# A change to a kernel

A Trainium2 kernel in Tile. Each change is traced through the code before it is run; then its result is given, and at the end why.

## The inputs

From the reference program:

~~~python
D_MODEL = 2048
BATCH = 1
SEQ = 256
DEPTH = 1
POOL_WIDTH = D_MODEL // 4
POOL_WINDOWS = (2, 4, 8, 16)
N_POOL_GROUPS = len(POOL_WINDOWS)
POOL_GROUP = POOL_WIDTH // N_POOL_GROUPS
RWKV_WIDTH = D_MODEL - POOL_WIDTH
HEAD_SIZE = 64
N_RWKV_HEADS = RWKV_WIDTH // HEAD_SIZE
DECAY_LORA = 64
AAA_LORA = 64
GATE_LORA = 224
RWKV_IN = 3 * RWKV_WIDTH + DECAY_LORA + AAA_LORA + GATE_LORA
IN_WIDTH = POOL_WIDTH + RWKV_IN
D_FF = 5632
MACARON_WEIGHT = 0.5
N_SUBLAYERS = 3
N_MOD = 3
NORM_EPS = 1e-6
LN_X_EPS = 1e-5 * HEAD_SIZE
kernel_name = 'hybrid_pool_rwkv7_macaron_block'
_drawn_inputs = setup_inputs
def setup_inputs(seed: int = 0) -> dict:
    key = jax.random.key(seed)
    ks = jax.random.split(key, 32)
    f32 = jnp.float32
    L, D = DEPTH, D_MODEL
    def nrm(k, shape, scale):
        return jax.random.normal(k, shape, f32) * scale
    return {
        'x': nrm(ks[0], (BATCH, SEQ, D), 1.0),
        'c': nrm(ks[1], (BATCH, D), 1.0),
        'w_ada': nrm(ks[2], (L, D, N_SUBLAYERS * N_MOD * D), 0.1 * D ** -0.5),
        'b_ada': nrm(ks[3], (L, N_SUBLAYERS * N_MOD * D), 0.02),
        'norm_pre': 1.0 + nrm(ks[4], (L, N_SUBLAYERS, D), 0.05),
        'norm_post': 1.0 + nrm(ks[5], (L, N_SUBLAYERS, D), 0.05),
        'ffn1_w_gate': nrm(ks[6], (L, D, D_FF), D ** -0.5),
        'ffn1_w_up': nrm(ks[7], (L, D, D_FF), D ** -0.5),
        'ffn1_w_down': nrm(ks[8], (L, D_FF, D), D_FF ** -0.5),
        'w_in': nrm(ks[9], (L, D, IN_WIDTH), D ** -0.5),
        'mu_shift': jax.random.uniform(ks[10], (L, RWKV_IN), f32, 0.0, 1.0),
        'pool_w': nrm(ks[11], (L, N_POOL_GROUPS, POOL_GROUP, POOL_GROUP), POOL_GROUP ** -0.5),
        'pool_scale': 1.0 + nrm(ks[12], (L, POOL_WIDTH), 0.1),
        'w0': jax.random.uniform(ks[13], (L, RWKV_WIDTH), f32, -6.0, 1.0),
        'w2': nrm(ks[14], (L, DECAY_LORA, RWKV_WIDTH), 0.1 * DECAY_LORA ** -0.5),
        'a0': nrm(ks[15], (L, RWKV_WIDTH), 0.1),
        'a2': nrm(ks[16], (L, AAA_LORA, RWKV_WIDTH), 0.5 * AAA_LORA ** -0.5),
        'g2': nrm(ks[17], (L, GATE_LORA, RWKV_WIDTH), GATE_LORA ** -0.5),
        'k_k': 0.85 + nrm(ks[18], (L, RWKV_WIDTH), 0.05),
        'k_a': 1.0 + nrm(ks[19], (L, RWKV_WIDTH), 0.05),
        'r_k': nrm(ks[20], (L, N_RWKV_HEADS, HEAD_SIZE), 0.1),
        'lnx_w': 1.0 + nrm(ks[21], (L, RWKV_WIDTH), 0.05),
        'lnx_b': nrm(ks[22], (L, RWKV_WIDTH), 0.02),
        'w_out': nrm(ks[23], (L, D, D), D ** -0.5),
        'ffn2_w_gate': nrm(ks[24], (L, D, D_FF), D ** -0.5),
        'ffn2_w_up': nrm(ks[25], (L, D, D_FF), D ** -0.5),
        'ffn2_w_down': nrm(ks[26], (L, D_FF, D), D_FF ** -0.5),
    }
def setup_inputs(seed=0):
    import zlib
    import numpy as np
    out = dict(_drawn_inputs(seed))
    spreads = {}
    factors = {'w2': 8.0, 'k_k': 2.977, 'lnx_b': 5.743}
    for name, (base, spread) in spreads.items():
        noise = np.random.default_rng([zlib.crc32(name.encode()), seed]).standard_normal(out[name].shape)
        drawn = base * np.exp(spread * noise) if base else spread * noise
        out[name] = jnp.asarray(drawn.astype(out[name].dtype))
    for name, factor in factors.items():
        out[name] = (out[name] * factor).astype(out[name].dtype)
    return out
~~~

## The kernel

This version passes the check below. Parts that the changes do not touch are left out, as marked.

~~~python
from contextlib import ExitStack
import numpy as np
import concourse.bacc as bacc
import concourse.bass as bass
import concourse.tile as tile
from concourse import mybir
from concourse.bass_utils import run_bass_kernel_spmd
F32 = mybir.dt.float32
F32R = mybir.dt.float32r
AF = mybir.ActivationFunctionType
ALU = mybir.AluOpType
PSUM = bass.MemoryType.PSUM
P = 128
T = 256
D = 2048
KD = D // P
DFF = 5632
EPS = 1e-6
LN_EPS = 1e-5 * 64
FF_GROUPS = (12, 12, 12, 8)
FF_OUTER = 6
# ... lines 22 to 28 left out
NC = T // C
B = 8
LEVEL0 = B.bit_length() - 1
LOG_DECAY = -float(np.exp(-0.5))
CONST_LAYOUT = (("ident", P), ("blocks", P), ("center", C), ("tri", P), ("gmask", P),
                ("lmask", 6 * C), ("eye", C), ("recip", 4 * 16),
                ("same", P), ("bmask", C // B), ("imask", B))
def constant_pack():
    p, f = np.arange(P)[:, None], np.arange(P)[None, :]
    q, j = p % C, np.arange(C)[None, :]
    same = (p // C == f // C).astype(np.float32)
    levels = []
    for i in range(6):
        s = 1 << i
        levels.append((q == j) | ((q // (2 * s) == j // (2 * s)) & (q % (2 * s) >= s) & (j % (2 * s) < s)))
    recip = np.concatenate([1.0 / np.minimum(np.arange(1, 17), w) for w in POOL_WINDOWS])
    parts = {
        "ident": p == f,
# ... lines 47 to 51 left out
        "eye": q == j,
        "recip": np.broadcast_to(recip, (P, 64)),
        "same": p // B == f // B,
        "bmask": q // B == np.arange(C // B)[None, :],
        "imask": q % B == np.arange(B)[None, :],
    }
    return np.ascontiguousarray(np.concatenate([parts[k].astype(np.float32) for k, _ in CONST_LAYOUT], 1))
class Block:
    def __init__(self, ctx, tc, I, out):
        self.ctx, self.tc, self.nc, self.I, self.out = ctx, tc, tc.nc, I, out
        pool = lambda name, bufs, **kw: ctx.enter_context(tc.tile_pool(name=name, bufs=bufs, **kw))
# ... lines 63 to 68 stand in the diff
        return f"{s}_{self.uid}"
    def tile(self, pool, shape, dt=F32, tag=None, **kw):
        return pool.tile(shape, dt, tag=tag, name=self.name(tag), **kw)
    def constants(self):
        nc, const = self.nc, self.const
        width = sum(w for _, w in CONST_LAYOUT)
        ct = self.tile(const, [P, width], tag="consts")
        nc.sync.dma_start(ct, self.I["consts"])
        at = 0
        for key, w in CONST_LAYOUT:
            setattr(self, key, ct[:, at:at + w])
            at += w
        self.ones = self.tile(const, [P, P], tag="ones")
        nc.vector.memset(self.ones, 1.0)
        self.eps = self.tile(const, [P, 1], tag="eps")
        nc.vector.memset(self.eps, EPS)
        self.ln_eps = self.tile(const, [P, 1], tag="ln_eps")
        nc.vector.memset(self.ln_eps, LN_EPS)
    def load_columns(self, groups):
# ... lines 88 to 90 left out
        for key, ap in groups:
            n = ap.shape[0] // P
            off = 0
            while off < n:
                take = min(n - off, P - used)
                cur.append((key, ap, off, take, used))
                used += take
                off += take
                if used == P:
                    sets.append((cur, used))
                    cur, used = [], 0
        if cur:
            sets.append((cur, used))
        with self.tc.tile_pool(name="psc", bufs=2, space=PSUM) as psc, \
                self.tc.tile_pool(name="stage", bufs=2) as stage:
            for si, (items, used) in enumerate(sets):
                st = self.tile(stage, [P, P], tag="stage")
                for key, ap, off, take, at in items:
                    nc.sync.dma_start(st[at:at + take, :],
                                      ap[off * P:(off + take) * P].rearrange("(n p) -> n p", p=P))
                ps = self.tile(psc, [P, P], tag="psc")
                nc.tensor.transpose(ps[:, :used], st[:used, :], self.ident[:used, :used])
                ct = self.tile(self.const, [P, P], tag=f"cols{si}")
                nc.vector.tensor_copy(ct[:, :used], ps[:, :used])
                for key, ap, off, take, at in items:
                    self.col.setdefault(key, []).append((off, take, ct, at))
                if any(it[0] == "a0" for it in items):
                    ng = self.tile(self.const, [P, P], tag=f"ng{si}")
                    nc.vector.tensor_scalar(ng[:, :used], ct[:, :used], -1.0, None, ALU.mult)
                    for key, ap, off, take, at in items:
                        self.col.setdefault("-" + key, []).append((off, take, ng, at))
# ... lines 122 to 127 left out
        for off, take, ct, at in self.col[key]:
# ... lines 129 to 132 left out
        for off, take, ct, at in self.col[key]:
# ... lines 134 to 136 left out
    def load(self, w, kt0, nkt, c0, nc_, tag="raw", bufs=None):
        raw = self.tile(self.raws, [P, nkt, nc_], tag=tag, **({"bufs": bufs} if bufs else {}))
        self.nc.sync.dma_start(
            raw, w[kt0 * P:(kt0 + nkt) * P, c0:c0 + nc_].rearrange("(k p) c -> p k c", p=P))
        return raw
    def split(self, raw):
        nc = self.nc
        shape = list(raw.shape)
        hi = self.tile(self.split_pool, shape, F32R, tag="hi")
        lo = self.tile(self.split_pool, shape, F32R, tag="lo")
        with self.tc.high_priority():
            nc.scalar.copy(hi, raw)
            nc.vector.tensor_tensor(lo, raw, hi.bitcast(F32), ALU.subtract)
        return hi, lo
    def mm3(self, ps, hi, lo, x, start, stop):
        nc = self.nc
        nc.tensor.matmul(ps, hi, x[:, 0, :], start=start, stop=False)
        nc.tensor.matmul(ps, hi, x[:, 1, :], start=False, stop=False)
        nc.tensor.matmul(ps, lo, x[:, 0, :], start=False, stop=stop)
    def ada_begin(self, order):
# ... lines 157 to 159 left out
        self.mod = self.tile(self.const, [P, 9, KD], tag="mod")
    def ada_step(self, psum):
# ... lines 162 to 166 left out
        if k4 == 0:
            self.acc = [self.tile(self.accs, [P, 512], tag="acc") for _ in cols]
        for half in range(2):
            raws = [self.load(self.I["w_ada"], 4 * k4 + 2 * half, 2, v * D + q * 512, 512, "ada", self.ada_bufs)
                    for v, q in cols]
            for i in range(2):
                k = 4 * k4 + 2 * half + i
                ck = self.csilu[:, k:k + 1]
                for raw, acc in zip(raws, self.acc):
                    if k == 0:
                        nc.vector.tensor_scalar(acc, raw[:, i, :], ck, None, ALU.mult)
                    else:
                        nc.vector.scalar_tensor_tensor(acc, raw[:, i, :], ck, acc, ALU.mult, ALU.add)
        if k4 == 3:
            for (v, q), acc in zip(cols, self.acc):
                ps = self.tile(psum, [P, 512], tag="mm")
                for j in range(4):
                    nc.tensor.transpose(ps[:, j * P:(j + 1) * P], acc[:, j * P:(j + 1) * P], self.ident)
                m = self.mod[:, v, 4 * q:4 * q + 4]
                nc.vector.tensor_reduce(m, ps.rearrange("p (j t) -> p j t", j=4), mybir.AxisListType.X, ALU.add)
                for a, n_, ap in self.columns("b_ada", v * KD + 4 * q, 4):
                    nc.vector.tensor_tensor(m[:, a:a + n_], m[:, a:a + n_], ap, ALU.add)
# ... lines 189 to 199 left out
    def ln_exp(self, *args, **kw):
        a = self.nc.scalar.activation(*args, **kw)
        self.tc.add_manual_dep(
            a.ins, self.table.ins.name,
            mybir.DependencyInfo(mybir.DependencyClass.NoSync, mybir.DependencyReason.DATA),
            reason="activation table")
        return a
    def rsqrt(self, out, x, v, tmp, scale, bias):
        nc = self.nc
        if x is not None:
            nc.vector.tensor_scalar(v, x, scale, bias, ALU.mult, ALU.add)
        self.ln_exp(out, v, AF.Ln)
        self.ln_exp(out, out, AF.Exp, scale=-0.5)
# ... lines 213 to 218 stand in the diff
        nc.vector.tensor_tensor(block[:, 0, :], block[:, 0, :], block[:, 1, :], ALU.add)
        nc.tensor.matmul(ps, self.ones, block[:, 0, :], start=first, stop=last)
# ... lines 221 to 227 stand in the diff
        for q in range(4):
            sq = self.work()
            self.nc.scalar.activation(sq, self.xT[:, 4 * q:4 * q + 4, :], AF.Square)
            self.sums(ps, sq, q == 0, q == 3)
# ... lines 232 to 238 stand in the diff
            nc.vector.scalar_tensor_tensor(gs[:, a:a + n], self.mod[:, 3 * s + 1, 4 * q + a:4 * q + a + n], 1.0, ap,
                                           ALU.add, ALU.mult)
# ... lines 241 to 253 stand in the diff
        for a, n, ap in self.columns("norm_post", s * KD, KD):
            nc.vector.scalar_tensor_tensor(g[:, a:a + n], self.mod[:, 3 * s + 2, a:a + n], 1.0, ap,
                                           ALU.add, ALU.mult)
# ... lines 257 to 287 stand in the diff
            nc.vector.tensor_tensor(t, r, szz, ALU.mult)
            nc.vector.scalar_tensor_tensor(t, sxz, 2.0, t, ALU.mult, ALU.add)
# ... lines 290 to 300 stand in the diff
            block(q)
            for i, (w, c0, n, outs, parts) in enumerate(loads):
                raw = self.load(w, 4 * q, 4, c0, n)
                tick(q, i)
                nk = min(4, piece // n)
                if parts is not None:
                    banks = [outs() for _ in range(n // (2 * P))]
                    row = [(i * P, banks[i // 2][:, i % 2, :], i % 2 == 0, i % 2 == 1) for i in range(n // P)]
                else:
                    row = outs
                for pc in range(0, 4, nk):
                    hi, lo = self.split(raw[:, pc:pc + nk, :])
                    for off, ps, first, last in row:
                        for k in range(nk):
                            kt = 4 * q + pc + k
                            cs = slice(off, off + P)
                            start, stop = (pc + k == 0, pc + k == 3) if parts is not None else (kt == 0, kt == KD - 1)
                            self.mm3(ps, hi[:, k, cs], lo[:, k, cs], self.hT[:, kt], first and start, last and stop)
                if parts is not None:
                    for i, ps in enumerate(banks):
                        part = parts[:, 2 * i:2 * i + 2, :]
                        if q == 0:
                            nc.scalar.copy(part, ps)
                        else:
                            nc.vector.tensor_tensor(part, part, ps, ALU.add)
    def ffn(self, wg, wu, wd, every, mm, actp, block, outer_tick, spill, post_begin):
        nc = self.nc
        chunk = 0
        def tick(more=True):
            nonlocal chunk
            chunk += 1
            if more and chunk % every == 0:
                self.ada_step(mm)
        def act(gate, up):
            nonlocal last
            s = self.tile(actp, [P, T], tag="silu", bufs=2)
            last = nc.scalar.activation(s, gate, AF.Silu)
            nc.vector.tensor_tensor(s, s, up, ALU.mult)
            a = self.tile(actp, [P, 2, T], F32R, tag="act")
            nc.scalar.copy(a[:, 0, :], s)
            nc.vector.tensor_tensor(a[:, 1, :], s, a[:, 0, :].bitcast(F32), ALU.subtract)
            acts.append(a)
        last = None
        acts = []
        pss = [[self.tile(mm, [P, 2, T], tag="mm") for _ in range(FF_OUTER // 2)] for _ in range(2)]
        pick = lambda which, f: pss[which][f // 2][:, f % 2, :]
        loads = []
        for f in range(0, FF_OUTER, 4):
            for which, w in enumerate((wg, wu)):
                n = min(4, FF_OUTER - f)
                loads.append((w, f * P, n * P, [(i * P, pick(which, f + i), i % 2 == 0, i % 2 == 1)
                                                for i in range(n)], None))
        for f in range(0, spill, 2):
            for which, w in enumerate((wg, wu)):
                part = 2 * f + 2 * which
                loads.append((w, (FF_OUTER + f) * P, 2 * P, lambda: self.tile(mm, [P, 2, T], tag="mm"),
                              self.yT[:, part:part + 2, :]))
        self.outer(loads, block, outer_tick, 1024)
        for f in range(FF_OUTER):
            act(pick(0, f), pick(1, f))
        for f in range(spill):
            at = 2 * (f - f % 2) + f % 2
            act(self.yT[:, at, :], self.yT[:, at + 2, :])
        f0 = 0
        for gi, n in enumerate(FF_GROUPS):
            for f in range(f0 if gi else FF_OUTER + spill, f0 + n, 2):
                pss = []
                for w in (wg, wu):
                    ps = [self.tile(mm, [P, 2, T], tag="mm")[:, 0, :] for _ in range(2)]
                    pss.append(ps)
                    for kc in range(2):
                        raw = self.load(w, 8 * kc, 8, f * P, 2 * P)
                        tick()
                        for pc in range(2):
                            hi, lo = self.split(raw[:, 4 * pc:4 * pc + 4, :])
                            for c in range(2):
                                for k in range(4):
                                    kt = 8 * kc + 4 * pc + k
                                    cs = slice(c * P, (c + 1) * P)
                                    self.mm3(ps[c], hi[:, k, cs], lo[:, k, cs], self.hT[:, kt],
# ... lines 381 to 410 stand in the diff
        nc = self.nc
        with self.tc.tile_pool(name="psx", bufs=4, space=PSUM) as psx:
            for tt in range(2):
                raw = self.load(self.I["x"], tt, 1, 0, D)[:, 0, :]
                for q in range(4):
                    ps = self.tile(psx, [P, 512], tag="psx")
                    for j in range(4):
                        nc.tensor.transpose(ps[:, j * P:(j + 1) * P], raw[:, (4 * q + j) * P:(4 * q + j + 1) * P],
# ... lines 419 to 457 stand in the diff
            self.ada_step(self.mm)
    def mixer(self, ctx):
        nc, tc, I = self.nc, self.tc, self.I
        pool = lambda name, bufs, **kw: ctx.enter_context(tc.tile_pool(name=name, bufs=bufs, **kw))
        self.chunks = 0
        self.mm = pool("mmx", 2, space=PSUM)
        self.pa = pool("pa", 1, space=PSUM)
# ... lines 465 to 470 stand in the diff
        xa = self.tile(self.w1, [P, T], tag="xa")
        xg = self.tile(self.w1, [P, 2, T], tag="xg")
        nc.vector.memset(xw[C:C + 1, :], 1.0)
        last = []
        def lora(i, ps):
            if i == 0:
                self.shift(xa, ps, "mu_shift", 36)
                last.append(nc.scalar.activation(xw[:C, :], xa[:C, :], AF.Tanh))
            else:
                key, j = (("mu_shift", 37), ("mu_tail", 0))[i - 1]
                t = self.tile(self.small, [P, T], tag="t1", bufs=4)
                self.shift(t, ps, key, j)
                last.append(nc.scalar.activation(xg[:, i - 1, :], t, AF.Sigmoid))
        state, rkv = {}, {}
        def take(which, j, ps):
            t = self.tile(self.w2p, [P, T], tag="rkv"[which], bufs=4)
            self.shift(t, ps, "mu_shift", which * NP + j)
            rkv[j, which] = t
        def stage(n):
            if n - 2 in state:
                self.rwkv_b(n - 2, state[n - 2])
            if n - 1 in state:
                self.rwkv_m(n - 1, state[n - 1])
        bank = lambda tag: self.tile(self.pa, [P, 2, T], tag=tag)
        banks = [bank(t) for t in ("sa", "ga", "pb", "zb", "sb")]
        loads = [(w_in, lora0, 352, [(0, banks[0][:, 0, :], True, False), (P, banks[0][:, 1, :], False, True),
                                     (352 - P, banks[1][:, 0, :], True, True)], None)]
# ... lines 498 to 504 stand in the diff
        self.xw, self.xa, self.xg = xw, xa, xg
        for i in range(2):
            for which in range(3):
                take(which, i, banks[2 + which][:, i, :])
        for g in range(NP // 2):
            lw = self.load_lora(g)
            if g:
                for which in range(3):
                    self.dense(w_in, POOL_WIDTH + which * R + g * 2 * P, 2, self.hT,
                               lambda i, ps: take(which, 2 * g + i, ps))
            for i in range(2):
                j = 2 * g + i
                stage(j)
                state[j] = self.rwkv_a(j, *(rkv[j, w] for w in range(3)), lw, i)
        stage(NP)
        stage(NP + 1)
        for h in range(2):
            self.dense(w_in, h * 2 * P, 2, self.hT, lambda i, ps: self.pool_branch(2 * h + i, ps))
        for k in range(KD):
            y = self.yT[:, k, :]
            nc.scalar.copy(self.hT[:, k, 0, :], y)
# ... lines 526 to 536 stand in the diff
        PAD = 16
        pw = self.tile(self.w2p, [P, P], tag="pool_w", bufs=1)
        nc.sync.dma_start(pw, self.I["pool_w"][i])
        work = self.tile(self.w2p, [P, 2, NC, P], tag="G", bufs=3).rearrange("p a c t -> p (a c t)")
        u, *s = [work[:, n * (PAD + T):(n + 1) * (PAD + T)] for n in range(3)]
        for t in [u] + s:
            nc.vector.memset(t[:, :PAD], 0.0)
        nc.scalar.copy(u[:, PAD:], ps)
        cur, step = u, 1
        while step < win:
            nxt = s[0] if cur is not s[0] else s[1]
            nc.vector.tensor_tensor(nxt[:, PAD:], cur[:, PAD:], cur[:, PAD - step:PAD + T - step], ALU.add)
            cur, step = nxt, 2 * step
        pooled = s[0] if cur is not s[0] else s[1]
        head, rest = slice(PAD, PAD + 16), slice(PAD + 16, PAD + T)
        nc.vector.scalar_tensor_tensor(pooled[:, rest], cur[:, rest], 1.0 / win, u[:, rest], ALU.mult, ALU.subtract)
        nc.vector.tensor_tensor(pooled[:, head], cur[:, head], self.recip[:, i * 16:(i + 1) * 16], ALU.mult)
# ... lines 554 to 556 left out
        nc.scalar.activation(self.yT[:, i, :], po, AF.Copy, scale=self.column("pool_scale", i))
    def load_lora(self, g):
        nc, I = self.nc, self.I
        cs = slice(g * 2 * P, (g + 1) * 2 * P)
        w2 = self.tile(self.w2p, [C + 1, 2 * P], tag="lw2")
        a2 = self.tile(self.w2p, [P, 2 * P], tag="la2")
        g2 = self.tile(self.w2p, [P, 2, 2 * P], tag="lg2")
        nc.sync.dma_start(w2[:C, :], I["w2"][:, cs])
        nc.sync.dma_start(w2[C:C + 1, :], I["w0"][cs].rearrange("(n p) -> n p", n=1))
        nc.sync.dma_start(a2[C:, :], I["a2"][:, cs])
        nc.sync.dma_start(g2[:, 0, :], I["g2"][:P, cs])
        nc.vector.memset(g2[:32, 1, :], 0.0)
        nc.sync.dma_start(g2[32:, 1, :], I["g2"][P:, cs])
        return w2, a2, g2
    def rwkv_a(self, j, r, k, v, lw, i):
        nc = self.nc
        w2, a2, g2 = lw
        cs = slice(i * P, (i + 1) * P)
        hs = (slice(0, C), slice(C, P))
        t1 = lambda: self.tile(self.small, [P, T], tag="t1", bufs=4)
# ... lines 577 to 579 left out
        ps = sa()
        for tt in range(2):
            nc.tensor.matmul(ps[:, tt * P:(tt + 1) * P], self.xw[:, tt * P:(tt + 1) * P], w2[:, cs],
                             start=True, stop=True)
        nc.tensor.matmul(ps[:, T:], a2[C:, cs], self.xa[C:, :], start=True, stop=True)
        e = self.tile(self.w2p, [P, 2 * T], tag="sig", bufs=1)
        self.ln_exp(e[:, :T], ps[:, :T], AF.Exp, scale=-1.0)
        self.ln_exp(e[:, T:], ps[:, T:], AF.Exp, scale=-1.0, bias=self.column("-a0", j))
        self.ln_exp(e, e, AF.Ln, bias=1.0)
        self.ln_exp(e, e, AF.Exp, scale=-1.0)
# ... lines 590 to 592 left out
        nc.scalar.activation(sq, k, AF.Square, scale=k_k)
        ps = sa()
        L, ns = ps[:, :T], ps[:, T:]
        for tt in range(2):
# ... lines 597 to 602 left out
        self.ln_exp(Wi, L, AF.Exp, scale=-1.0)
# ... lines 604 to 609 left out
        nc.scalar.activation(kp, a, AF.Identity, bias=self.column("1-k_a", j), scale=self.column("k_a", j))
# ... lines 611 to 620 left out
        G = self.tile(self.w2p, [P, 2, NC, P], tag="G", bufs=3)
# ... lines 622 to 634 left out
        ps = sa()[:, :T]
        nc.tensor.matmul(ps, self.blocks, rk, start=True, stop=True)
# ... lines 637 to 639 left out
    def rwkv_m(self, j, st):
# ... lines 641 to 645 left out
        zb = lambda: self.tile(self.pa, [P, 512], tag="zb")
# ... lines 647 to 657 left out
        ps = pb()[:, :NC * B * B]
        nc.tensor.matmul(ps, self.same, dg.rearrange("p c s t -> p (c s t)"), start=True, stop=True)
        ps = ps.rearrange("p (c s t) -> p c s t", c=NC, s=B)
        x = self.tile(self.w1, [P, NC, B], tag="x")
        nc.vector.tensor_copy(x, self.imask.unsqueeze(1).broadcast_to([P, NC, B]))
        for s_ in range(B - 1):
            n = B - 1 - s_
            tmp = self.tile(self.w1, [P, NC, B], tag="xt")
# ... lines 666 to 670 left out
        ps = ch(pb()[:, :T])
# ... lines 672 to 695 left out
        ps = pb()[:, :NC * H].rearrange("p (c t) -> p c t", c=NC)
# ... lines 697 to 701 left out
        ps = zb()[:, :NC * H].rearrange("p (c t) -> p c t", c=NC)
# ... lines 703 to 708 left out
        ps = ch(pb()[:, :T])
# ... lines 710 to 720 left out
        ps = zb().rearrange("p (c t) -> p c t", c=NC)
# ... lines 722 to 725 left out
    def rwkv_b(self, j, st):
# ... lines 727 to 729 left out
        sb = lambda n: self.tile(self.pa, [P, 512], tag="sb")[:, :n]
        t2 = lambda: self.tile(self.w2p, [P, T], tag="t2", bufs=3)
        yp = self.tile(self.pa, [P, 512], tag="y")[:, :T]
        for c in range(NC):
# ... lines 734 to 737 left out
            rh = self.tile(self.w2p, [P, C], tag="rh")
            nc.scalar.copy(rh, ps)
            ps = sb(C)
            for h in range(2):
                nc.tensor.matmul(ps[hs[h]], X[hs[h], c], rh[hs[h]], start=True, stop=True)
            nc.scalar.copy(SV[hs[0], c, 0, :], ps[hs[0]])
            nc.vector.tensor_copy(SV[hs[1], c, 1, :], ps[hs[1]])
            if c < NC - 1:
                ps = sb(C)
                for h in range(2):
                    nc.tensor.matmul(ps[hs[h]], bt[:, c, hs[h]], SV[:, c, h, :], start=True, stop=True)
                for h in range(2):
                    if c == 0:
                        nc.scalar.copy(S0[hs[h], 1, h, :], ps[hs[h]])
                    else:
                        nc.vector.scalar_tensor_tensor(S0[hs[h], c + 1, h, :], S0[hs[h], c, h, :],
                                                       W[hs[h], c, :], ps[hs[h]], ALU.mult, ALU.add)
            ts = slice(c * C, (c + 1) * C)
# ... lines 756 to 760 left out
        nc.scalar.activation(sq, yp, AF.Square)
        ps = sb(T)
        nc.tensor.matmul(ps, self.blocks, sq, start=True, stop=True)
        var, inv = t2(), t2()
        self.rsqrt(inv, ps, var, sq, 1.0 / C, LN_EPS)
        nc.vector.scalar_tensor_tensor(inv, yp, self.column("lnx_w", j), inv, ALU.mult, ALU.mult)
        nc.vector.scalar_tensor_tensor(inv, inv, self.column("lnx_b", j), st["bv"], ALU.add, ALU.add)
        ps = sb(T)
        for kt in range(2):
            nc.tensor.matmul(ps, st["g2"][:, kt, st["cs"]], self.xg[:, kt, :], start=kt == 0, stop=kt == 1)
        nc.vector.tensor_tensor(self.yT[:, 4 + j, :], inv, ps, ALU.mult)
    def vectors(self):
        I = self.I
        return [("norm_pre", I["norm_pre"]), ("norm_post", I["norm_post"]), ("c", I["c"]),
                ("pool_scale", I["pool_scale"]), ("k_k", I["k_k"]),
                ("b_ada", I["b_ada"]), ("a0", I["a0"]), ("k_a", I["k_a"]), ("r_k", I["r_k"]),
                ("lnx_w", I["lnx_w"]), ("lnx_b", I["lnx_b"]), ("mu_shift", I["mu_shift"][:38 * P]),
                ("mu_tail", I["mu_shift"][RWKV_IN - P:])]
    def begin(self):
        nc = self.nc
        self.xT = self.tile(self.big, [P, KD, T], tag="xT")
        self.yT = self.tile(self.big, [P, KD, T], tag="yT")
        self.hT = self.tile(self.big, [P, KD, 2, T], F32R, tag="hT")
        self.load_columns(self.vectors())
        self.csilu = self.tile(self.const, [P, KD], tag="csilu")
        for a, n, ap in self.columns("c", 0, KD):
            self.use_ln_exp([nc.scalar.activation(self.csilu[:, a:a + n], ap, AF.Silu)])
        self.load_x()
    def phase(self, ctx, raws, split, ada_bufs):
        tc = self.tc
# ... lines 791 to 807 stand in the diff
                    self.ada_step(mm)
                self.pre_block(0, q)
            def outer_tick(q, i):
                if i % 2 == 0 and q < 3:
                    self.ada_step(mm)
            self.ffn(I["ffn1_w_gate"], I["ffn1_w_up"], I["ffn1_w_down"], 3, mm, actp, block, outer_tick, FF_SPILL,
                     lambda banks: (self.ada_finish(5, mm), self.post_begin(0, 0.5, banks)))
            self.post_end(True)
        with ExitStack() as ph:
            self.phase(ph, 2, 4, 2)
# ... lines 818 to 831 stand in the diff
FLAT = {"c", "b_ada", "norm_pre", "norm_post", "mu_shift", "pool_scale", "w0", "a0", "k_k", "k_a", "r_k",
        "lnx_w", "lnx_b"}
def host_layout(inputs):
    arrays = {}
    for n in NAMES:
        a = np.asarray(inputs[n])[0]
        arrays[n] = np.ascontiguousarray(a.reshape(-1) if n in FLAT else a)
    arrays["consts"] = constant_pack()
    return arrays
def kernel(**inputs):
    arrays = host_layout(inputs)
    nc = bacc.Bacc("TRN2", target_bir_lowering=False, num_devices=1)
    I = {n: nc.dram_tensor(f"in_{n}_dram", a.shape, F32, kind="ExternalInput").ap() for n, a in arrays.items()}
    out = nc.dram_tensor("out_0_dram", (T, D), F32, kind="ExternalOutput").ap()
    with tile.TileContext(nc) as tc, ExitStack() as ctx:
        Block(ctx, tc, I, out).run()
    r = run_bass_kernel_spmd(nc, [{f"in_{n}_dram": a for n, a in arrays.items()}], core_ids=[0])
    return np.asarray(r.results[0]["out_0_dram"]).reshape(1, T, D)
~~~

## The check

Each version is built for the chip and then run in the instruction-level simulator with its race detector on. The run must end, and the outputs must be finite and agree with the reference within bounds. A version can fail by a data race, a semaphore race, a deadlock, NaN or inf, wrong values, a read of memory that it has not written, or a refusal by the build. The simulator fills memory that was never written with NaN and refuses most reads of bytes that still belong to an earlier tile. Tile gives a tile its slot at its first write; tiles of one tag take their slots in the order in which the code first writes them, while other ready work may be reordered; a deadlock over slots is found when the kernel is built.

## Change 1, to the kernel above

~~~diff
--- before.py
+++ after.py
@@ -63,6 +63,7 @@
         self.const = pool("const", 1)
         self.big = pool("big", 1)
         self.accs = pool("accs", 2)
+        self.small = pool("small", 2)
         self.uid = 0
     def name(self, s):
         self.uid += 1
@@ -213,6 +214,14 @@
         nc.scalar.activation(tmp, out, AF.Square)
         nc.vector.scalar_tensor_tensor(tmp, v, -0.5, tmp, ALU.mult, ALU.mult)
         nc.vector.scalar_tensor_tensor(out, tmp, 1.5, out, ALU.add, ALU.mult)
+    def rsqrt_now(self, out, x, v, tmp, scale, bias):
+        nc = self.nc
+        self.ln_exp(out, x, AF.Ln, scale=scale, bias=bias)
+        nc.vector.tensor_scalar(v, x, -0.5 * scale, -0.5 * EPS, ALU.mult, ALU.add)
+        self.ln_exp(out, out, AF.Exp, scale=-0.5)
+        nc.vector.tensor_tensor(tmp, v, out, ALU.mult)
+        nc.vector.tensor_tensor(tmp, tmp, out, ALU.mult)
+        nc.vector.scalar_tensor_tensor(out, tmp, 1.5, out, ALU.add, ALU.mult)
     def sums(self, ps, block, first, last):
         nc = self.nc
         nc.vector.tensor_tensor(block[:, :2, :], block[:, :2, :], block[:, 2:, :], ALU.add)
@@ -221,7 +230,7 @@
     def rstd(self, ss, key):
         r = self.tile(self.const, [P, T], tag=key)
         v, tmp = (self.tile(self.small, [P, T], tag="t1", bufs=4) for _ in range(2))
-        self.rsqrt(r, ss, v, tmp, 1.0 / D, EPS)
+        self.rsqrt_now(r, ss, v, tmp, 1.0 / D, self.eps)
         return r
     def pre_begin(self, psum):
         ps = self.tile(psum, [P, 512], tag="mm")[:, :T]
@@ -232,7 +241,7 @@
         self.sxx = self.tile(self.const, [P, T], tag="sxx")
         self.nc.scalar.copy(self.sxx, ps)
         self.pre_r = self.rstd(self.sxx, "rpre")
-    def pre_block(self, s, q):
+    def pre_block(self, s, q, n=4):
         nc = self.nc
         gs = self.tile(self.small, [P, 4], tag="gs")
         for a, n, ap in self.columns("norm_pre", s * KD + 4 * q, 4):
@@ -241,13 +250,19 @@
         t = self.work()
         for i in range(4):
             nc.scalar.activation(t[:, i, :], self.xT[:, 4 * q + i, :], AF.Copy, scale=gs[:, i:i + 1])
-        nc.vector.tensor_tensor(t, t, self.pre_r.unsqueeze(1).broadcast_to([P, 4, T]), ALU.mult)
         for i in range(4):
+            if i % n == 0:
+                nc.vector.tensor_tensor(t[:, i:i + n, :], t[:, i:i + n, :],
+                                        self.pre_r.unsqueeze(1).broadcast_to([P, n, T]), ALU.mult)
             k = 4 * q + i
             sh = self.mod[:, 3 * s, k:k + 1]
             nc.scalar.activation(self.hT[:, k, 0, :], t[:, i, :], AF.Identity, bias=sh)
             nc.vector.scalar_tensor_tensor(self.hT[:, k, 1, :], t[:, i, :], sh, self.hT[:, k, 0, :].bitcast(F32),
                                            ALU.add, ALU.subtract)
+    def next_block(self, s, q):
+        n = 4 if q else 1
+        self.post_update(q, n)
+        self.pre_block(s, q, n)
     def post_begin(self, s, weight, banks):
         nc = self.nc
         g = self.tile(self.small, [P, KD], tag="gpost")
@@ -257,31 +272,51 @@
         if weight != 1.0:
             nc.vector.tensor_scalar(g, g, weight, None, ALU.mult)
         self.post_g, self.post_s = g, banks
+    def post_sums(self, tiles, first=False, last=False):
+        for ps, t in zip(self.post_s, tiles):
+            self.nc.tensor.matmul(ps, self.ones, t, start=first, stop=last)
     def post_block(self, q):
         nc = self.nc
-        n = 1 if q == 3 else 4
-        for k in range(4 * q, 4 * q + 4, n):
-            y, x = self.yT[:, k:k + n, :], self.xT[:, k:k + n, :]
-            first, last = k == 0, k == KD - n
-            for i in range(3):
-                if i == 1:
-                    for j in range(n):
-                        nc.scalar.activation(y[:, j, :], y[:, j, :], AF.Copy, scale=self.post_g[:, k + j:k + j + 1])
-                    if len(self.post_s) == 1:
-                        break
-                w = self.work()[:, :n, :]
-                if i == 1:
-                    nc.vector.tensor_tensor(w, x, y, ALU.mult)
-                else:
-                    nc.scalar.activation(w, y, AF.Square)
-                ps = self.post_s[i]
-                if n == 4:
-                    self.sums(ps, w, first, False)
-                else:
-                    nc.tensor.matmul(ps, self.ones, w[:, 0, :], start=False, stop=last)
+        qs = slice(4 * q, 4 * q + 4)
+        y, x = self.yT[:, qs, :], self.xT[:, qs, :]
+        tiles = []
+        for i in range(len(self.post_s)):
+            w = self.work()
+            if i == 1:
+                nc.vector.tensor_tensor(w, x, y, ALU.mult)
+            else:
+                nc.scalar.activation(w, y, AF.Square)
+            if i == 0:
+                for j in range(4):
+                    nc.scalar.activation(y[:, j, :], y[:, j, :], AF.Copy, scale=self.post_g[:, 4 * q + j:4 * q + j + 1])
+            t = self.sum()
+            nc.vector.tensor_tensor(w[:, :2, :], w[:, :2, :], w[:, 2:, :], ALU.add)
+            nc.vector.tensor_tensor(t, w[:, 0, :], w[:, 1, :], ALU.add)
+            tiles.append(t)
+        return lambda: self.post_sums(tiles, first=q == 0)
+    def post_tile(self, k, y=None):
+        nc = self.nc
+        g = self.post_g[:, k:k + 1]
+        if y is None:
+            y = self.yT[:, k, :]
+        tiles = [self.sum() for _ in self.post_s]
+        nc.scalar.activation(tiles[0], y, AF.Square)
+        if len(tiles) > 1:
+            nc.vector.scalar_tensor_tensor(tiles[1], y, g, self.xT[:, k, :], ALU.mult, ALU.mult)
+            nc.scalar.activation(tiles[2], y, AF.Square, scale=g)
+        nc.scalar.activation(self.yT[:, k, :], y, AF.Copy, scale=g)
+        return tiles
+    def post_last(self, third, fourth):
+        for i, ps in enumerate(self.post_s):
+            self.nc.tensor.matmul(ps, self.ones, third[i], start=False, stop=False)
+            self.nc.tensor.matmul(ps, self.ones, fourth[i], start=False, stop=True)
+    def post_pair(self, a, b):
+        for t, u in zip(a, b):
+            self.nc.vector.tensor_tensor(t, t, u, ALU.add)
+        return a
     def post_end(self, more):
         nc = self.nc
-        r = self.rstd(self.post_s[0], "rpost")
+        r = self.rpost = self.rstd(self.post_s[0], "rpost")
         if more:
             sxz, szz = self.post_s[1:]
             t = self.tile(self.small, [P, T], tag="t1", bufs=4)
@@ -290,11 +325,15 @@
             nc.vector.tensor_tensor(t, t, r, ALU.mult)
             nc.vector.tensor_tensor(self.sxx, self.sxx, t, ALU.add)
             self.pre_r = self.rstd(self.sxx, "rpre")
-        rb = r.unsqueeze(1).broadcast_to([P, 4, T])
-        for q in range(4):
-            qs = slice(4 * q, 4 * q + 4)
-            nc.vector.tensor_tensor(self.yT[:, qs, :], self.yT[:, qs, :], rb, ALU.mult)
-            nc.vector.tensor_tensor(self.xT[:, qs, :], self.xT[:, qs, :], self.yT[:, qs, :], ALU.add)
+    def post_update(self, q, n):
+        nc = self.nc
+        for op in (ALU.mult, ALU.add):
+            for k in range(4 * q, 4 * q + 4, n):
+                y, x = self.yT[:, k:k + n, :], self.xT[:, k:k + n, :]
+                if op == ALU.mult:
+                    nc.vector.tensor_tensor(y, y, self.rpost.unsqueeze(1).broadcast_to([P, n, T]), op)
+                else:
+                    nc.vector.tensor_tensor(x, x, y, op)
     def outer(self, loads, block, tick, piece):
         nc = self.nc
         for q in range(4):
@@ -381,30 +420,50 @@
                                              kt == 0, kt == KD - 1)
                 for c in range(2):
                     act(pss[0][c], pss[1][c])
-            if gi == len(FF_GROUPS) - 1:
+            final = gi == len(FF_GROUPS) - 1
+            pending = lambda: None
+            if final:
                 self.use_ln_exp([last])
                 post_begin([self.tile(mm, [P, 512], tag="mm")[:, :T] for _ in range(3)])
             for cb in range(4):
                 ps = [self.tile(mm, [P, 2, T], tag="mm")[:, 0, :] for _ in range(4)]
-                for kc in range(n // 4):
-                    raw = self.load(wd, f0 + 4 * kc, 4, cb * 512, 512)
-                    tick(gi < len(FF_GROUPS) - 1)
-                    for pc in range(2):
-                        hi, lo = self.split(raw[:, 2 * pc:2 * pc + 2, :])
-                        for c in range(4):
-                            for k in range(2):
-                                kt = 4 * kc + 2 * pc + k
-                                cs = slice(c * P, (c + 1) * P)
-                                self.mm3(ps[c], hi[:, k, cs], lo[:, k, cs], acts[kt],
-                                         kt == 0, kt == n - 1)
-                for c in range(4):
+                def take(c):
                     y = self.yT[:, 4 * cb + c, :]
                     if gi == 0:
                         nc.vector.tensor_copy(y, ps[c])
                     else:
                         nc.vector.tensor_tensor(y, y, ps[c], ALU.add)
-                if gi == len(FF_GROUPS) - 1:
-                    self.post_block(cb)
+                done = []
+                for kc in range(n // 4):
+                    raw = self.load(wd, f0 + 4 * kc, 4, cb * 512, 512)
+                    tick(not final)
+                    end = final and cb == 3 and kc == n // 4 - 1
+                    parts = [(pc, self.split(raw[:, 2 * pc:2 * pc + 2, :])) for pc in range(2)]
+                    for group in ([parts] * 4 if end else [[p] for p in parts]):
+                        for c in ([len(done)] if end else range(4)):
+                            for pc, (hi, lo) in group:
+                                for k in range(2):
+                                    kt = 4 * kc + 2 * pc + k
+                                    cs = slice(c * P, (c + 1) * P)
+                                    self.mm3(ps[c], hi[:, k, cs], lo[:, k, cs], acts[kt],
+                                             kt == 0, kt == n - 1)
+                        if end:
+                            if c == 2:
+                                self.post_sums(done[0])
+                            take(c)
+                            done.append(self.post_tile(4 * cb + c))
+                            if c == 1:
+                                done[0] = self.post_pair(*done)
+                pending()
+                if not final:
+                    for c in range(4):
+                        take(c)
+                elif cb < 3:
+                    for c in range(4):
+                        take(c)
+                    pending = self.post_block(cb)
+                else:
+                    self.post_last(done[2], done[3])
             f0 += n
             acts = []
     def load_x(self):
@@ -419,39 +478,57 @@
                                             self.ident)
                     nc.vector.tensor_copy(self.xT[:, 4 * q:4 * q + 4, tt * P:(tt + 1) * P],
                                           ps.rearrange("p (j t) -> p j t", j=4))
-    def store_x(self):
-        nc = self.nc
-        with self.tc.tile_pool(name="psx2", bufs=4, space=PSUM) as psx:
-            outs = [self.tile(self.raws, [P, D], tag="raw") for _ in range(2)]
-            for q in range(4):
-                for tt in range(2):
-                    ps = self.tile(psx, [P, 512], tag="psx")
-                    for j in range(4):
-                        nc.tensor.transpose(ps[:, j * P:(j + 1) * P],
-                                            self.xT[:, 4 * q + j, tt * P:(tt + 1) * P], self.ident)
-                    o = outs[tt][:, q * 512:(q + 1) * 512]
-                    nc.scalar.copy(o, ps)
-                    nc.sync.dma_start(self.out[tt * P:(tt + 1) * P, q * 512:(q + 1) * 512], o)
+    def store_x(self, mm):
+        nc = self.nc
+        outs = [self.tile(self.raws, [P, D], tag="raw") for _ in range(2)]
+        for q in range(4):
+            self.post_update(q, 2)
+            for tt in range(2):
+                ps = self.tile(mm, [P, 512], tag="mm")
+                for j in range(4):
+                    nc.tensor.transpose(ps[:, j * P:(j + 1) * P],
+                                        self.xT[:, 4 * q + j, tt * P:(tt + 1) * P], self.ident)
+                o = outs[tt][:, q * 512:(q + 1) * 512]
+                nc.scalar.copy(o, ps)
+                nc.sync.dma_start(self.out[tt * P:(tt + 1) * P, q * 512:(q + 1) * 512], o)
     def shift(self, out, ps, key, i):
         nc = self.nc
         nc.scalar.activation(out, ps, AF.Copy, scale=self.column("1-" + key, i))
         nc.vector.scalar_tensor_tensor(out[:, 1:], ps[:, :T - 1], self.column(key, i), out[:, 1:],
                                        ALU.mult, ALU.add)
-    def dense(self, w, c0, n, x, cb):
-        ps = self.tile(self.mm, [P, 2, T], tag="mm")
+    def dense(self, w, c0, n, x, cb, mid=lambda: None, banks=None):
+        if banks is None:
+            both = self.tile(self.mm, [P, 2, T], tag="mm")
+            ps = [both[:, c, :] for c in range(n)]
+        else:
+            ps = banks
         for kc in range(2):
             raw = self.load(w, 8 * kc, 8, c0, n * P)
             self.tick()
+            if kc:
+                mid()
+            tail = []
             for pc in range(4):
-                hi, lo = self.split(raw[:, 2 * pc:2 * pc + 2, :])
+                parts = self.split(raw[:, 2 * pc:2 * pc + 2, :])
+                if banks is not None and kc == 1 and pc >= 2:
+                    tail.append((pc, parts))
+                    continue
                 for c in range(n):
-                    for k in range(2):
-                        kt = 8 * kc + 2 * pc + k
-                        cs = slice(c * P, (c + 1) * P)
-                        self.mm3(ps[:, c, :], hi[:, k, cs], lo[:, k, cs], x[:, kt], kt == 0 and c == 0,
-                                 kt == KD - 1 and c == n - 1)
-        for c in range(n):
-            cb(c, ps[:, c, :])
+                    self.dense_piece(ps, x, kc, pc, parts, c, banks is not None, n)
+            for c in range(n if tail else 0):
+                for pc, parts in tail:
+                    self.dense_piece(ps, x, kc, pc, parts, c, True, n)
+                cb(c, ps[c])
+        if banks is None:
+            for c in range(n):
+                cb(c, ps[c])
+    def dense_piece(self, ps, x, kc, pc, parts, c, own, n):
+        hi, lo = parts
+        for k in range(2):
+            kt = 8 * kc + 2 * pc + k
+            cs = slice(c * P, (c + 1) * P)
+            self.mm3(ps[c], hi[:, k, cs], lo[:, k, cs], x[:, kt], kt == 0 and (own or c == 0),
+                     kt == KD - 1 and (own or c == n - 1))
     def tick(self):
         self.chunks += 1
         if self.chunks % 4 == 0 and self.ada_pos < 8 * 8:
@@ -465,6 +542,7 @@
         self.w1 = pool("w1", 1)
         self.w2p = pool("w2p", 2)
         self.work = lambda: self.tile(self.w2p, [P, 4, T], tag="G", bufs=3)
+        self.sum = lambda: self.tile(self.w2p, [P, T], tag="rkv"[self.uid % 3], bufs=4)
         w_in = I["w_in"]
         lora0 = POOL_WIDTH + 3 * R
         xw = self.tile(self.w1, [C + 1, T], tag="xw")
@@ -498,7 +576,7 @@
         for which in range(3):
             loads.append((w_in, POOL_WIDTH + which * R, 2 * P,
                           [(i * P, banks[2 + which][:, i, :], i == 0, i == 1) for i in range(2)], None))
-        self.outer(loads, lambda q: self.pre_block(1, q), lambda q, i: self.tick(), 512)
+        self.outer(loads, lambda q: self.next_block(1, q), lambda q, i: self.tick(), 512)
         for i in range(3):
             lora(i, banks[i // 2][:, i % 2, :])
         self.use_ln_exp(last)
@@ -526,11 +604,20 @@
             nc.vector.tensor_tensor(self.hT[:, k, 1, :], y, self.hT[:, k, 0, :].bitcast(F32), ALU.subtract)
         self.ada_finish(8, self.mm)
         self.post_begin(1, 1.0, [bank(t)[:, 0, :] for t in ("sa", "ga", "pb")])
-        for q in range(8):
+        pending = lambda: None
+        done = []
+        def tail(i, ps):
+            done.append(self.post_tile(KD - 2 + i, ps))
+        for q in range(7):
             self.dense(I["w_out"], q * 2 * P, 2, self.hT,
-                       lambda i, ps: nc.scalar.copy(self.yT[:, 2 * q + i, :], ps))
+                       lambda i, ps: nc.scalar.copy(self.yT[:, 2 * q + i, :], ps), pending)
+            pending = lambda: None
             if q % 2:
-                self.post_block(q // 2)
+                pending = self.post_block(q // 2)
+        pair = self.post_pair(*[self.post_tile(KD - 4 + i) for i in range(2)])
+        self.dense(I["w_out"], 7 * 2 * P, 2, self.hT, tail, lambda: self.post_sums(pair),
+                   [bank(t)[:, 0, :] for t in ("zb", "sb")])
+        self.post_last(*done)
         self.post_end(True)
     def pool_branch(self, i, ps):
         nc, win = self.nc, POOL_WINDOWS[i]
@@ -791,17 +878,20 @@
         self.ada_bufs = ada_bufs
         self.raws = ctx.enter_context(tc.tile_pool(name=self.name("raws"), bufs=raws))
         self.split_pool = ctx.enter_context(tc.tile_pool(name=self.name("split"), bufs=split))
-        self.small = ctx.enter_context(tc.tile_pool(name=self.name("small"), bufs=2))
-        self.work = lambda: self.tile(self.small, [P, 4, T], tag="work", bufs=2)
+    def work_pool(self, ctx):
+        pool = ctx.enter_context(self.tc.tile_pool(name=self.name("work"), bufs=2))
+        self.work = lambda: self.tile(pool, [P, 4, T], tag="work")
+        self.sum = lambda: self.tile(pool, [P, T], tag="sum", bufs=6)
     def run(self):
         I, tc = self.I, self.tc
         self.constants()
         with ExitStack() as ph:
             self.phase(ph, 4, 4, 4)
+            self.work_pool(ph)
             self.begin()
             self.ada_begin((1, 0, 2, 4, 3, 5, 7, 6, 8))
             mm = ph.enter_context(tc.tile_pool(name="mm1", bufs=8, space=PSUM))
-            actp = ph.enter_context(tc.tile_pool(name="act1", bufs=15))
+            actp = ph.enter_context(tc.tile_pool(name="act1", bufs=14))
             self.pre_begin(mm)
             def block(q):
                 while self.ada_pos < 4 * (q + 1):
@@ -818,14 +908,13 @@
             self.mixer(ph)
         with ExitStack() as ph:
             self.phase(ph, 4, 4, 4)
+            self.work_pool(ph)
             mm = ph.enter_context(tc.tile_pool(name="mm2", bufs=8, space=PSUM))
-            actp = ph.enter_context(tc.tile_pool(name="act2", bufs=15))
-            self.ffn(I["ffn2_w_gate"], I["ffn2_w_up"], I["ffn2_w_down"], 12, mm, actp, lambda q: self.pre_block(2, q), lambda q, i: None, 0,
+            actp = ph.enter_context(tc.tile_pool(name="act2", bufs=14))
+            self.ffn(I["ffn2_w_gate"], I["ffn2_w_up"], I["ffn2_w_down"], 12, mm, actp, lambda q: self.next_block(2, q), lambda q, i: None, 0,
                      lambda banks: (self.ada_finish(9, mm), self.post_begin(2, 0.5, banks[:1])))
             self.post_end(False)
-        with ExitStack() as ph:
-            self.phase(ph, 4, 4, 4)
-            self.store_x()
+            self.store_x(mm)
 NAMES = ("x", "c", "w_ada", "b_ada", "norm_pre", "norm_post", "ffn1_w_gate", "ffn1_w_up", "ffn1_w_down",
          "w_in", "mu_shift", "pool_w", "pool_scale", "w0", "w2", "a0", "a2", "g2", "k_k", "k_a", "r_k",
          "lnx_w", "lnx_b", "w_out", "ffn2_w_gate", "ffn2_w_up", "ffn2_w_down")
~~~

### Trace

1. The diff, in its order.
- `small` becomes a kernel-wide pool with bufs=2: tags `t1` (4), `gs`, `gpost`.
- `rsqrt_now` is new, and `rstd` calls it with the tile `self.eps`.
- `pre_block` gains `n`. `next_block` is new.
- `post_block` now returns a closure over `sum` tiles. `post_sums`, `post_tile`, `post_last`, `post_pair` and `post_update` are new. `post_end` keeps `self.rpost`.
- `ffn`: the last `cb` of the last group runs column by column, and sums are deferred through `pending`.
- `store_x` uses tag `mm` of the FFN pool.
- `dense` gains `mid`, `banks` and `dense_piece`.
- The mixer gets `self.sum` on tags r, k and v, bufs=4. The `w_out` loop is split into seven plus one.
- `work_pool`: `work` 2 x 4 KiB, `sum` 6 x 1 KiB. `actp` goes from 15 to 14.
- The last phase is merged into the second FFN.

2. `rsqrt_now`. The first op gives ln(scale·x + eps), and `v` = -0.5·(scale·x + EPS). Exp with scale -0.5 gives y, `tmp` = v·y·y, and the result is (tmp + 1.5)·y, a Newton step. `self.eps` is memset in `constants` before any phase. The operands are [P, T] in SBUF or one PSUM input, legal for VectorE and ScalarE. This closes.

3. `pre_block`. Does the loop `for a, n, ap in self.columns("norm_pre", s * KD + 4 * q, 4)` overwrite the argument `n`? It does. `load_columns` packs `norm_pre` first: 48 columns at 0..47 of set 0, so a request for 4 columns lies in one piece. The helper body is left out, but the use `gs[:, a:a + n]` shows that `n` is the piece width, here 4. Then `i % 4 == 0` fires once, at i=0, on `t[:, 0:4, :]`, as before. The per-tile split is lost, but the values are the same.

4. `post_update`. For q=0, n=1, four multiplies by `rpost` are followed by four adds, each touching its own k. For other q in `next_block` one multiply and one add cover four tiles. `rpost` is written in `post_end`, and the next `rpost` tile is written only at the following `post_end`, after all updates. `next_block` updates xT before `pre_block` reads it. This closes.

5. SBUF in phase 1, bytes per partition. Visible const: 4928 + 512 + 64 + 1536 (cols) + 512 (ng) + about 512 for the `1-` columns + 576 + 64 + 3072 = 11776. acc 4096; small 4096 + 64 + 128 = 4288; big 65536; raw 32768; ada 16384; hi and lo 32768; work 8192; sum 6144; act 28672; silu 2048. The total is 212672, against about 208 KiB. It fits with little room. Tiles in left-out lines could shift it, so a refusal is possible but not shown.

6. `post_block` and `post_sums` flags. In `ffn` the block(0) closure runs in cb=1 with `first=True`, block(1) in cb=2, and block(2) in cb=3. `post_last` carries `stop=True`. Each accumulator has its own bank. The start comes before every other matmul on that bank, so the accumulation values are sound if every step can run.

7. PSUM slots of `mm` (8) in the last group. cb=0 takes 4 and cb=1 takes 4. `pending()` then first-writes three accumulators after cb=0's four are read by `take`. cb=2 needs 4: one is free, and three come from cb=1, freed by its `take`. No read there waits on a later write. This closes.

8. The last `cb` in phase 1, where `post_begin(0, 0.5, banks)` keeps three banks. With n=8, `end` is true at cb=3, kc=1. `[parts] * 4` with `[len(done)]` gives c = 0, 1, 2, 3, so each column finishes its own contraction. `take(c)` precedes `post_tile(12 + c)`, which reads that yT tile. The indices are right.

9. Slots of tag `sum` (bufs=6) over the same stretch. After cb=2, `pending = self.post_block(cb)` has written three tiles, B0, B1 and B2. Block(1)'s three were read by the `pending()` just before and can be freed. Their remaining readers are the matmuls inside `pending()`, which stands after the whole kc loop of cb=3.
- c=0: `post_tile(12)` writes three tiles, A0..A2. Six slots are held.
- c=1: `post_tile(13)` asks for three more, C0..C2, starting with `nc.scalar.activation(tiles[0], y, AF.Square)`. C0 needs a seventh slot.

10. Can any of the six be freed before C0 is written? A0 is read by `post_pair(*done)`, whose `nc.vector.tensor_tensor(t, t, u, ALU.add)` takes C0 as `u`, and then by `self.post_sums(done[0])` at c=2. So A0 needs C0, and A1 and A2 need C1 and C2, which come after C0 in the tag. B0 is read only by the matmul of the block(2) closure.

11. Could the scheduler pull that matmul forward, since B0 is ready? It accumulates into `self.post_s[0]`, which `self.post_sums(done[0])` also writes, earlier in the code. Both are writes to the same PSUM region, so the write-after-write dependency that Tile tracks keeps code order. Thus B0's release waits for the sum of A0+C0, which waits for C0, which waits for a slot. The same holds for B1 with C1 and B2 with C2. All six slots are inside the cycle, on every schedule.

12. Does the same happen in the second FFN? It passes `banks[:1]`: one B, then A and C, three of six. `post_tile(14)` makes a fourth and `post_tile(15)` a fifth. No cycle.

13. The mixer. `self.uid % 3` is read before `name` increments it. `post_tile` makes three consecutive calls, so three different tags. In `post_block` a `work()` call between them gives steps of two, again three different tags. The block(2) closure, made at q=5, runs as `mid` of q=6, before `post_tile(12)`. Each tag then holds a 12-tile and a 13-tile, and the pair is summed in `mid` of the last `dense`, before `tail` makes more. Four slots per tag are enough. The `zb` and `sb` banks differ from the `sa`, `ga` and `pb` accumulators.

14. `dense` with `banks`: kc=0 with pc=0..3 and kc=1 with pc=0, 1 run at once. pc=2, 3 are kept in `tail`, two hi/lo pairs out of four slots (`phase(ph, 2, 4, 2)`). Start is at kt=0 and stop at kt=15 per bank. This closes.

15. `store_x(mm)` reads xT after `post_update(q, 2)`, and its 8 KiB output tiles fit the `raw` slots. Writers and readers are all tracked. Nothing fails here.

16. Ranking. The certain fault is in the first FFN: the block(2) sums hold three `sum` slots until after work that itself needs nine live tiles with bufs=6. It is met while the kernel is scheduled, before any simulation. The tight space total is only a possible refusal. The forecast is a slot deadlock found at the build.

Verdict before the run: it deadlocks (chance of passing: 4 in 100).

### Result

The version deadlocked.

~~~text
DeadlockException: Deadlock detected!
Tile gs_1328_10032 (needed by I-10033, InstTensorScalarPtr from kernel.py::248) is waiting for a slot of tag 'gs' of pool 'small' (bufs=2); all of that tag's slots are held by gs_1266_9638, gs_1296_9828.
Tile x_1567_11275 (needed by I-11276, InstTensorCopy from kernel.py::749) is waiting for a slot of tag 'x' of pool 'w1' (bufs=1); all of that tag's slots are held by x_1424_10525.
Tile hi_1278_9710 (needed by I-9712, InstTensorCopy from kernel.py::149) is waiting for a slot of tag 'hi' of pool 'split_1257' (bufs=4); all of that tag's slots are held by hi_1269_9656, hi_1271_9669, hi_1273_9682, hi_1275_9695.
Tile sum_1240_9513 (needed by I-9516, InstActivation from kernel.py::303) is waiting for a slot of tag 'sum' of pool 'work_7' (bufs=6); all of that tag's slots are held by sum_1218_9395, sum_1220_9400, sum_1222_9405, sum_1237_9493, sum_1238_9494, sum_1239_9495.
Tile raw_1287_9776 (needed by I-9777, InstDMACopy from kernel.py::140) is waiting for a slot of tag 'raw' of pool 'raws_1256' (bufs=2); all of that tag's slots are held by raw_1277_9708, raw_1282_9742.
Tile ada_1354_10182 (needed by I-10183, InstDMACopy from kernel.py::140) is waiting for a slot of tag 'ada' of pool 'raws_1256' (bufs=2); all of that tag's slots are held by ada_1352_10174, ada_1353_10176.
Tile acc_1350_10172 (needed by I-10178, InstTensorScalarPtr from kernel.py::178) is waiting for a slot of tag 'acc' of pool 'accs' (bufs=2); all of that tag's slots are held by acc_1108_8558, acc_1109_8559.
If the tiles on a line above must be live at the same time, raise bufs= for their tag or give some of them another tag.
  line 935, in kernel: with tile.TileContext(nc) as tc, ExitStack() as ctx:
~~~

## Trying a fix

Steps 9 to 11 found it. In pool work_7, sum_1240 is C0, wanted by line 303; the six holders are B (sum_1218, 1220, 1222) and A (sum_1237 to 1239). The block(2) matmuls must precede the column work, since three more slots exceed the space left.

~~~diff
--- before.py
+++ after.py
@@ -439,4 +439,7 @@
                     tick(not final)
                     end = final and cb == 3 and kc == n // 4 - 1
+                    if end:
+                        pending()
+                        pending = lambda: None
                     parts = [(pc, self.split(raw[:, 2 * pc:2 * pc + 2, :])) for pc in range(2)]
                     for group in ([parts] * 4 if end else [[p] for p in parts]):
~~~

B's matmuls now stand between kc=0 and kc=1 of the last cb, before the pair's matmuls, so C can take B's slots. The pair then releases C and its matmuls release A, which serve columns 14 and 15: six slots suffice. Start and stop flags, and the space total, are unchanged, and the second FFN needs fewer slots. The risk is a second fault in the mixer or in left-out lines that the deadlock hid. Chance of passing: 87 in 100.

The patched version passed the check.

The run confirms the moved `pending()` and the unchanged mixer in the simulator; the patched version was not run on a chip. The patch cures the fault, placing block(2)'s sums ahead of the work on `kc == 1` in the code. "must precede the column work" is too strong: by steps 10 and 11, preceding `self.post_sums(done[0])` suffices, though that placement was not run. The space argument rests on step 5, which guessed at left-out lines. In `pre_block` the loop's `n` still hides the argument.

## Why change 1 failed

The rule is that a slot returns only after all of its tile's readers, and it comes from the stated slot rules and the message. That the two sets of accumulating matmuls keep code order rests on Tile's dependency tracking. Before the change, `post_block` issued the matmuls of each `work` tile before it asked for the next, so no tile waited for a deferred reader.

On a chip. The build stops while the instructions are being ordered, so no program exists and nothing reaches a chip.

The trace in hindsight. The forecast was right, by the real cause. Steps 9 to 11 decided it: six slots are held at the first `sum` tile of `post_tile(13)`, and the matmuls that would free block(2)'s three keep their place behind `self.post_sums(done[0])`, which itself waits for that tile.

Step 16 is false in "work that itself needs nine live tiles": the column tail alone needs six (three per tile for two tiles), and nine counts the three block(2) tiles as well.

Step 5's total of 212672 bytes leaned on left-out lines. The patched version keeps the same pools, so its pass settles that space suffices. It also leaves the mixer as it was, which bears out step 13 on slots. The edit moves the sums in both FFNs, so for the failing version step 12 rests on its own count. Step 3 took the piece width from a left-out helper.

To carry over. When a change defers the reads of pooled tiles into a closure, count the tiles of that tag first written before the closure is called, and check whether anything ordered before the deferred reads, such as an earlier write to the same accumulator, waits for a tile that needs one of their slots.
